# A change to a kernel

A Trainium2 kernel in raw Bass. Each change is traced through the code before it is run; then its result is given, and at the end why.

## The inputs

From the reference program:

~~~python
D_MODEL = 1024
BATCH = 1
SEQ = 1024
DEPTH = 1
GRID_W = 64
CTX_LEN = 256
RET_HEADS = 4
RET_DV = D_MODEL // (2 * RET_HEADS)
RET_DK = RET_DV // 2
HG_HEADS = 4
HG_DV = D_MODEL // (2 * HG_HEADS)
HG_DK = HG_DV
RET_QK_W = RET_HEADS * RET_DK
RET_V_W = RET_HEADS * RET_DV
HG_K_W = HG_HEADS * HG_DK
HG_V_W = HG_HEADS * HG_DV
PROJ_WIDTHS = (RET_QK_W, RET_QK_W, RET_V_W, RET_V_W, HG_K_W, HG_K_W, HG_K_W, HG_V_W, HG_V_W)
PROJ_W = sum(PROJ_WIDTHS)
CHUNK = 64
ROPE_BASE = 10000.0
EPS = 1e-6
N_EXPERTS = 32
TOP_K = 4
D_FF = D_MODEL
SWIGLU_LIMIT = 7.0
SWIGLU_ALPHA = 1.702
MOE_BLOCK = 128
kernel_name = "hybrid_retention_hgrn2_moe_dit"
_drawn_inputs = setup_inputs
def setup_inputs(seed: int = 0) -> dict:
    key = jax.random.key(seed)
    ks = jax.random.split(key, 20)
    f32 = jnp.float32
    sd = D_MODEL ** -0.5
    nrm = lambda k, s: jax.random.normal(k, s, f32)
    return {
        "x": nrm(ks[0], (BATCH, SEQ, D_MODEL)),
        "c": nrm(ks[1], (BATCH, D_MODEL)),
        "ctx": nrm(ks[2], (BATCH, CTX_LEN, D_MODEL)),
        "c_ctx": nrm(ks[3], (D_MODEL,)),
        "w_ada": nrm(ks[4], (DEPTH, D_MODEL, 6 * D_MODEL)) * sd,
        "b_ada": nrm(ks[5], (DEPTH, 6 * D_MODEL)) * 0.02,
        "norm_mix_w": 1.0 + 0.02 * nrm(ks[6], (DEPTH, D_MODEL)),
        "norm_ffn_w": 1.0 + 0.02 * nrm(ks[7], (DEPTH, D_MODEL)),
        "w_in": nrm(ks[8], (DEPTH, D_MODEL, PROJ_W)) * sd,
        "w_out": nrm(ks[9], (DEPTH, D_MODEL, D_MODEL)) * sd,
        "hg_lb": nrm(ks[10], (DEPTH + 1, 2, HG_K_W)) * 0.5,
        "hg_norm_w": 1.0 + 0.02 * nrm(ks[11], (DEPTH, HG_DV)),
        "router_w": nrm(ks[12], (DEPTH, D_MODEL, N_EXPERTS)) * sd,
        "router_b": nrm(ks[13], (DEPTH, N_EXPERTS)) * 0.01,
        "w1": nrm(ks[14], (DEPTH, N_EXPERTS, D_MODEL, 2 * D_FF)) * sd,
        "b1": nrm(ks[15], (DEPTH, N_EXPERTS, 2 * D_FF)) * 0.02,
        "w2": nrm(ks[16], (DEPTH, N_EXPERTS, D_FF, D_MODEL)) * (D_FF ** -0.5),
        "b2": nrm(ks[17], (DEPTH, N_EXPERTS, D_MODEL)) * 0.02,
        "norm_final_w": 1.0 + 0.02 * nrm(ks[18], (D_MODEL,)),
    }
def setup_inputs(seed=0):
    import zlib
    import numpy as np
    out = dict(_drawn_inputs(seed))
    spreads = {}
    factors = {'hg_lb': 2.714,
     'hg_norm_w': 2.982,
     'router_b': 2.855,
     'b1': 6.587,
     'b2': 8.0,
     'norm_final_w': 2.874}
    for name, (base, spread) in spreads.items():
        noise = np.random.default_rng([zlib.crc32(name.encode()), seed]).standard_normal(out[name].shape)
        drawn = base * np.exp(spread * noise) if base else spread * noise
        out[name] = jnp.asarray(drawn.astype(out[name].dtype))
    for name, factor in factors.items():
        out[name] = (out[name] * factor).astype(out[name].dtype)
    return out
~~~

## The kernel

This version passes the check below. Parts that the changes do not touch are left out, as marked.

~~~python
from contextlib import ExitStack
from itertools import accumulate
import numpy as np
import concourse.bass as bass
from concourse import mybir
F32 = mybir.dt.float32
F32R = mybir.dt.float32r
U32 = mybir.dt.uint32
I32 = mybir.dt.int32
ALU = mybir.AluOpType
ACT = mybir.ActivationFunctionType
AX = mybir.AxisListType
P = 128
D = 1024
KT = D // P
CTX, SEQ = 256, 1024
CT, LT = CTX // P, SEQ // P
NT = CT + LT
N = CTX + SEQ
HEADS = 4
RDK = 64
HALF = RDK // 2
ADA = 6 * D
NE = 32
TOPK = 4
EPS = 1e-6
CAP = 256
LIMIT = 7.0
PARTS = SEQ // CAP
UNITS = NE + TOPK * SEQ // CAP
SLOTS = 4
WSLOT = 2048
PIECES, RING = 12, 4
SBUF_TOP = 229344
LEVELS = [64, 32, 16, 8, 4, 2, 1]
# ... lines 36 to 62 left out
    out["experts"] = np.tile(np.arange(NE, dtype=f)[None], (P, 1))
    place = np.arange(NE * SEQ)
    out["empty_lists"] = np.stack([SEQ + place % CAP, 0 * place], 1).astype(f)
    out["spare_rows"] = np.zeros((CAP, D), f)
    e, part = np.arange(NE)[:, None], CAP * np.arange(PARTS)[None]
# ... lines 68 to 72 left out
    def __init__(self, engine, sem, base=0):
        self.engine, self.sem, self.base, self.n = engine, sem, base, 0
    def did(self, ins):
        self.n += 1
        ins.then_inc(self.sem, 1)
        return self.n
    def wait(self, n=None):
        self.engine.wait_ge(self.sem, self.base + (self.n if n is None else n))
    def link(self, ins):
        self.did(ins)
        self.wait()
# ... lines 84 to 86 left out
    def sb(self, name, shape, dt=F32):
        return self.ctx.enter_context(self.nc.sbuf_tensor(name, shape, dt))
    def sb_twice(self, name, shape):
        at = -(-self.nc.sbuf_base // 32) * 32
        x = self.sb(name, shape)
        return x, self.nc.alloc_sbuf_tensor_at(name + "_r", shape, F32R, offset=at)
    def ps(self, name, shape=(P, 512), dt=F32):
        return self.ctx.enter_context(self.nc.psum_tensor(name, list(shape), dt))
    def sem(self, name):
        self.sems.append(self.sem_ctx.enter_context(self.nc.semaphore(name)))
        return self.sems[-1]
# ... lines 98 to 112 left out
        rows = t.sb("rows", [48, P])
# ... lines 114 to 116 left out
        ms = t.sb("ms", [P, NT])
# ... lines 118 to 122 left out
        part = t.sb("part", [P, 2, 512])
# ... lines 124 to 131 left out
        squared = t.sem("squared")
# ... lines 133 to 146 left out
        zeroed = t.sem("mod_zeroed")
# ... lines 148 to 150 left out
        ident = keep["ident"]
# ... lines 152 to 287 left out
    at = h * P + (O_ZF, O_ZB, O_HQ)[i]
# ... lines 289 to 292 left out
def hgrn2(nc, m, dram, keep):
    with ExitStack() as ctx:
# ... lines 295 to 297 left out
        HN = HT * P
# ... lines 299 to 301 left out
        KH = KT // 2
# ... lines 303 to 306 left out
        slots, slots_r, uT, ulo, uhi, ident = keep["slots"], keep["slots_r"], keep["uT"], keep["uT_r"], keep["uhi"], keep["ident"]
        AN = CTX + HN
        at = lambda name, size, offset, dt=F32R: nc.alloc_sbuf_tensor_at(name, [P, size], dt, offset=offset)
# ... lines 310 to 344 left out
        sq = t.sb("h_sq", [P, P])
        ms = t.sb("h_ms", [P, LT])
# ... lines 347 to 367 left out
        ps = [t.ps(f"h_ps{i}") for i in range(4)]
# ... lines 369 to 375 left out
        S = {x: t.sem("h_" + x) for x in names}
        v_out = [t.sem(f"h_v_out{i}") for i in range(4)]
# ... lines 378 to 499 left out
        def _(pe):
# ... lines 501 to 517 left out
            def turned_products(h, i, chunk, a, z):
# ... lines 519 to 523 left out
                hi, lo = Whi[c % 2], Wlo[c % 2]
# ... lines 525 to 695 left out
        def _(act):
# ... lines 697 to 707 left out
            def high_gates(pair):
                act.wait_ge(gw_in[pair], 16)
                act.activation(g_hi[pair][:], g_raw[pair][:], ACT.Copy).then_inc(S["gw_high"], 1)
# ... lines 711 to 971 left out
        def _(v):
# ... lines 973 to 988 left out
            def low_gates(pair):
                v.wait_ge(S["gw_high"], MADE[pair])
                v.tensor_tensor(g_lo[pair][:], g_raw[pair][:], g_hi[pair][:].bitcast(F32), ALU.subtract).then_inc(S["gw_low"], 1)
# ... lines 992 to 1032 left out
            def level(h, half, l):
                lo, hl = half * HN, LEVELS[l]
# ... lines 1035 to 1047 left out
            def states(h, d):
# ... lines 1049 to 1054 left out
                U = lambda i: ups[3 * d + i // 4][:, (i % 4) * P:(i % 4 + 1) * P]
                x, a = state[d], total[:, d, :]
                s.link(v.tensor_copy(x[:, LT, :], U(d)))
                first, order = (0, range(LT - 1)) if d == 0 else (LT - 1, range(LT - 1, 0, -1))
# ... lines 1059 to 1063 left out
            def pick(h, j):
# ... lines 1065 to 1165 left out
def project_retention(nc, m, dram, keep):
    with ExitStack() as ctx:
        t = Machine(nc, ctx).stage(keep)
        KH = KT // 2
        uhi, ulo, slots, slots_r = keep["uhi"], keep["uT_r"], keep["slots"], keep["slots_r"]
        held = t.sb("p_held", [P, 2 * WSLOT])
        whi = keep["early_hi"] + [t.sb("p_whi2", [P, WSLOT], F32R)]
# ... lines 1173 to 1179 left out
        pb = [t.ps(f"p_pb{i}") for i in range(4)]
        prow = t.ps("p_row")
        names = "w_high w_low done taken zeroed row_set ada_added row_summed row_ready row_out b_in trig_in g_sig turned_part turned".split()
        S = {x: t.sem("p_" + x) for x in names}
# ... lines 1184 to 1274 left out
        def _(v):
# ... lines 1276 to 1305 left out
            def rotate(i):
                a = keep["rqk"][:, CT + i, :].rearrange("p (g f d) -> p g f d", g=2 * HEADS, f=2)
                to = keep["rqk"][:, CT + i, :].rearrange("p (h q f d) -> p q h f d", h=HEADS, q=2, f=2)
                four = turns[i % 2]
# ... lines 1310 to 1329 left out
def retention(nc, m, dram, keep):
    with ExitStack() as ctx:
# ... lines 1332 to 1340 left out
        sq = t.sb("r_sq", [P, P])
        ms = [t.sb(f"r_ms{i}", [P, LT]) for i in range(2)]
# ... lines 1343 to 1346 left out
        ps = t.ps("r_ps")
# ... lines 1348 to 1350 left out
        S = {x: t.sem("r_" + x) for x in names}
        o = keep["ret_o"]
        ident = keep["ident"]
        both = lambda h: rqk[:, CT:, h * P:(h + 1) * P]
# ... lines 1355 to 1491 left out
        def _(v):
            c = Steps(v, S["dve"])
            def states(h):
# ... lines 1495 to 1498 left out
                U = lambda b, i: pu[i // 4][b * RDK:(b + 1) * RDK, (i % 4) * P:(i % 4 + 1) * P]
                X = lambda b, j: s_[b * RDK:(b + 1) * RDK, j, :]
                g0, g1 = dcol[0:RDK, h, 4:5], dcol[RDK:, h, 4:5]
# ... lines 1502 to 1511 left out
            def masked(h, g):
# ... lines 1513 to 1515 left out
                v.tensor_tensor(st[h % 2][:, 4 * g:4 * g + 4, :], ps[:].rearrange("p (i n) -> p i n", i=4), decay[:, h].unsqueeze(1).to_broadcast((P, 4, P)), ALU.mult).then_inc(S["st_ready"], 1)
            def finish(h, g):
# ... lines 1518 to 1521 left out
                for j in range(4 * g, 4 * g + 4):
                    v.scalar_tensor_tensor(o[:, h, j, :], po[g][:, (j % 4) * P:(j % 4 + 1) * P], ms[h % 2][:, j:j + 1], gate[:, j, h * P:(h + 1) * P], ALU.mult, ALU.mult).then_inc(S["o_ready"], 1)
# ... lines 1524 to 1534 left out
# ... lines 1535 to 1541 stand in the diff
        rw = t.sb("o_rw", [P, KT, NE])
        rb = t.sb("o_rb", [P, NE])
        earlier = t.sb("o_earlier", [P, P])
        tokens = t.sb("o_tokens", [P, LT])
        experts = t.sb("o_experts", [P, NE])
        base = t.sb("o_base", [P, NE])
        ones = t.sb("o_ones", [P, P])
# ... lines 1549 to 1555 stand in the diff
        warm = t.sb("o_warm", [P, 1])
        vv = [t.sb(f"o_v{j}", [P, D]) for j in range(2)]
# ... lines 1558 to 1560 left out
        top = t.sb("o_top", [P, LT, 8])
        topi = t.sb("o_topi", [P, LT, 8], U32)
        topf = t.sb("o_topf", [P, LT, TOPK])
# ... lines 1564 to 1571 stand in the diff
        dest = t.sb("o_dest", [P, LT * TOPK])
        desti = t.sb("o_desti", [P, LT * TOPK], U32)
# ... lines 1574 to 1576 left out
        mine = t.sb("o_mine", [NE, PARTS, UNITS])
# ... lines 1578 to 1593 stand in the diff
        block = ctx.enter_context(nc.Block())
        NCONST = 8
        @block.sync
# ... lines 1597 to 1603 stand in the diff
            sp.dma_start(fw[:], dram["norm_ffn_w"].to_broadcast((P, D))).then_inc(S["const_in"], 16)
            for i in range(2):
                load(i)
            sp.dma_start(rw[:], dram["router_w"][0].rearrange("(k p) e -> p k e", p=P)).then_inc(S["rw_in"], 16)
            sp.dma_start(rb[:], dram["router_b"].to_broadcast((P, NE))).then_inc(S["const_in"], 16)
            sp.dma_start(tokens[:], dram["tokens"]).then_inc(S["const_in"], 16)
            sp.dma_start(experts[:], dram["experts"]).then_inc(S["const_in"], 16)
            sp.dma_start(iota[:], dram["unit_ids"]).then_inc(S["const_in"], 16)
# ... lines 1612 to 1636 stand in the diff
                if i == 0:
# ... lines 1638 to 1640 left out
                for n in range(2):
                    for k in range(4):
                        src = keep["ret_o"][:, k, i, :] if n == 0 else keep["hg_o"][:, i, k * P:(k + 1) * P]
                        tt = pe.transpose(tb[n][:, k * P:(k + 1) * P], src, ident[:])
                    tt.then_inc(S["m_turned"], 1)
            def project_out(i):
# ... lines 1647 to 1652 stand in the diff
                        pe.wait_ge(S["mlo_ready"], 2 * i + k // 4 + 1)
                    if i == 0 and k % 2 == 0:
                        pe.wait_ge(S["wlo_made"], k // 2 + 1)
                    for n in range(2):
# ... lines 1657 to 1659 left out
                        pe.matmul(out, mhi[i % 2][:, k, :], wlo[k // 2][:, w], start=False, stop=False)
                        mm = pe.matmul(out, mlo[i % 2][:, k, :], whi[k // 2][:, w], start=False, stop=(k == KT - 1))
                mm.then_inc(S["y_done"], 1)
            def project_last(i):
# ... lines 1664 to 1669 stand in the diff
                            pe.wait_ge(S["mlo_ready"], 2 * i + k // 4 + 1)
                        w = slice(k % 2 * D + n * 512, k % 2 * D + (n + 1) * 512)
                        out = py[i % 2][:, n, :]
                        pe.matmul(out, mhi[i % 2][:, k, :], whi[k // 2][:, w], start=(k == 0), stop=False)
# ... lines 1674 to 1676 left out
            def logits(i):
                pe.wait_ge(S["v_ready"], i + 1)
                pe.wait_ge(S["mlo_ready"], 2 * min(LT, i + 3))
                for n in range(2):
                    for k in range(4):
# ... lines 1682 to 1687 stand in the diff
                    mm = pe.matmul(pl[:, 0:NE], vT[:, k, :], rw[:, k, :], start=(k == 0), stop=(k == KT - 1))
                mm.then_inc(S["logits_done"], 1)
            def places(i):
                pe.wait_ge(S["sel_ready"], i + 1)
# ... lines 1692 to 1697 stand in the diff
            keep_warm(12, 1)
            turn_merged(0)
            for i in range(LT):
# ... lines 1701 to 1708 left out
                if i == 0:
                    pe.wait_ge(S["rw_in"], 16)
                    pe.wait_ge(S["late_in"], 16)
# ... lines 1712 to 1725 stand in the diff
            pe.wait_ge(S["unit_step"], 2)
            pe.matmul(pl[0:1, 0:4 * UNITS], ones[0:NE, 0:1], units[:].rearrange("e a u -> e (a u)"), start=True, stop=True).then_inc(S["counted"], 1)
            pe.wait_ge(S["b1_in"], 16)
# ... lines 1729 to 1734 stand in the diff
                for n in range(2):
                    act.wait_ge(S["m_turned"], 2 * i + n + 1)
                    act.activation(mhi[i % 2][:, 4 * n:4 * n + 4, :], tb[n][:].rearrange("p (k n) -> p k n", k=4), ACT.Copy).then_inc(S["mhi_ready"], 1)
            def root(i):
# ... lines 1739 to 1745 stand in the diff
                act.wait_ge(S["top_ready"], i + 1)
                act.activation(ex[:, i, :], ex[:, i, :], ACT.Exp).then_inc(S["exped"], 1)
            def turned_rows(i):
                for n in range(2):
                    act.wait_ge(S["v_turned"], 2 * i + n + 1)
                    act.wait_ge(S["logits_done"], i)
                    act.activation(vT[:, 4 * n:4 * n + 4, :], tb[n][:].rearrange("p (k n) -> p k n", k=4), ACT.Copy).then_inc(S["vT_ready"], 1)
            act.wait_ge(S["set"], 3)
            for j in range(SLOTS):
                act.wait_ge(keep["w_out_in"][j], 16)
# ... lines 1756 to 1762 stand in the diff
                    high_rows(i + 1)
                if i >= 2:
                    exponents(i - 2)
# ... lines 1766 to 1779 stand in the diff
                act.activation(whi[i][:], raw[i][:], ACT.Copy).then_inc(S["first_high"], 1)
            act.wait_ge(S["first_high"], RING - 1)
        @block.vector
        def _(v):
            c = Steps(v, S["dve"])
            def low_rows(i):
                for n in range(2):
                    v.wait_ge(S["mhi_ready"], 2 * i + n + 1)
# ... lines 1788 to 1809 stand in the diff
                        y.then_inc(S["h_ready"], 1)
            def normed(i):
                r, o = ms[i % 2], vv[i % 2]
                v.wait_ge(S["root_ready"], i + 1)
                c.link(v.reciprocal(r[:], r[:]))
# ... lines 1815 to 1821 stand in the diff
                v.tensor_tensor(lg[:, i, :], pl[:, 0:NE], rb[:], ALU.add).then_inc(S["lg_ready"], 1)
                v.wait_ge(S["lg_ready"], i + 1)
                c.link(v.max(out=top[:, i, :], in_=lg[:, i, :]))
                c.did(v.max_index(out=topi[:, i, :], in_max=top[:, i, :], in_values=lg[:, i, :]))
                v.tensor_tensor(ex[:, i, :], top[:, i, 0:TOPK], top[:, i, 0:1].to_broadcast((P, TOPK)), ALU.subtract).then_inc(S["top_ready"], 1)
# ... lines 1827 to 1834 stand in the diff
            def targets(i):
# ... lines 1836 to 1848 stand in the diff
            v.memset(eps[:], EPS).then_inc(S["set"], 1)
            v.memset(yo[:], 0.0).then_inc(S["zeroed"], 1)
            for j in range(SLOTS):
                v.wait_ge(S["whi_made"], j + 1)
# ... lines 1853 to 1858 stand in the diff
            c.link(v.scalar_tensor_tensor(scale[:], scale[:], 1.0, fw[:], ALU.add, ALU.mult))
# ... lines 1860 to 1885 stand in the diff
            begin, begin_all = iota[:, UNITS + 1:UNITS + 1 + PARTS], iota[:, UNITS + 1 + PARTS:]
            v.wait_ge(S["counted"], 1)
            c.link(v.tensor_copy(cnt[:, 0:1], pl[0:NE, 0:1]))
            c.link(v.tensor_tensor(more[:, 1, :], cnt[:, 0:1].to_broadcast((NE, PARTS)), begin, ALU.subtract))
            c.link(v.tensor_scalar(more[:, 0, :], more[:, 1, :], 0.0, None, ALU.is_gt))
            c.link(v.memset(more[0:1, 0, 0:1], 1.0))
            v.tensor_reduce(n_parts[:], more[:, 0, :], AX.X, ALU.add).then_inc(S["unit_step"], 1)
# ... lines 1893 to 1899 left out
            c.link(v.tensor_reduce(keep["own"][0:NE], mine[:].rearrange("e j u -> e u j"), AX.X, ALU.add))
            c.did(v.tensor_scalar(units[:, 0, :], keep["own"][0:NE], ids, None, ALU.mult))
# ... lines 1902 to 1908 left out
            for at in range(NE, P, NE):
                c.did(v.tensor_copy(keep["own"][at:at + NE], keep["own"][0:NE]))
            v.wait_ge(S["counted"], 3)
            v.tensor_copy(keep["units"][:], pl[0:1, 0:4 * UNITS]).then_inc(S["units_done"], 1)
# ... lines 1913 to 1919 stand in the diff
        @block.gpsimd
        def _(g):
            t.clear_stale(g)
            g.wait_ge(keep["emptied"], 32)
            for n in range(LT * TOPK):
                if n % TOPK == 0:
                    g.wait_ge(S["dest_ready"], n // TOPK + 1)
                    g.wait_ge(S["pairs_ready"], n // TOPK + 1)
                g.indirect_dma_start(dram["lists"], bass.IndirectOffsetOnAxis(ap=desti[:, n:n + 1], axis=0),
                                     pairs[:, n // TOPK, n % TOPK, :], None).then_inc(S["scattered"], 16)
            g.wait_ge(S["scattered"], 16 * TOPK * LT)
            g.dma_start(keep["lists"][:], dram["lists"][0:CAP, :].rearrange("(b p) c -> p b c", p=P)).then_inc(keep["lists_in"], 16)
def resident(nc, keep):
    at = SBUF_TOP
# ... lines 1934 to 1936 left out
        keep[name] = nc.alloc_sbuf_tensor_at(name, [P, tiles, HEADS * P], F32, offset=at)
    for name, shape in (("decay", [P, HEADS, P]), ("dcol", [P, HEADS, 5])):
        at -= -(-4 * shape[1] * shape[2] // 32) * 32
        keep[name] = nc.alloc_sbuf_tensor_at(name, shape, F32, offset=at)
    keep["ret_top"] = at
def shared(nc, keep):
    at = SBUF_TOP
    def top(name, shape, dt=F32):
        nonlocal at
        at -= 4 * int(np.prod(shape[1:]))
        return nc.alloc_sbuf_tensor_at(name, shape, dt, offset=at)
# ... lines 1948 to 1954 stand in the diff
# ... lines 1955 to 1962 left out
def experts(nc, m, dram, keep):
    with ExitStack() as ctx:
        t = Machine(nc, ctx).stage(keep)
        NB = CAP // P
        KH = KT // 2
        more = [t.sb_twice(f"e_slot{i}", [P, WSLOT]) for i in range(SLOTS, PIECES)]
# ... lines 1969 to 1975 stand in the diff
        ahi, alo = t.sb("e_ahi", [P, KT, CAP], F32R), t.sb("e_alo", [P, KT, CAP], F32R)
# ... lines 1977 to 1982 left out
        ms, power = t.sb("e_ms", [P, LT + NB]), t.sb("e_power", [P, LT])
# ... lines 1984 to 1994 left out
        S = {n: t.sem("e_" + n) for n in names}
        total_in = [t.sem(f"e_total_in{i}") for i in range(LT)]
        gath = [t.sem(f"e_gath{i}") for i in range(NB)]
        ident, U, own = keep["ident"], keep["units"], keep["own"]
# ... lines 1999 to 2133 left out
        def _(pe):
# ... lines 2135 to 2147 left out
            with pe.Fori(0, n_units) as u:
                cnt = count_of(pe, u)
                base = u * GROUPS + FIRST
                def body(nb):
# ... lines 2152 to 2156 left out
                    def turn_act(hf):
                        g = ACT_GROUP[nb][hf]
# ... lines 2159 to 2166 stand in the diff
                        out = acc[ACC_OF[i // 2]]
# ... lines 2168 to 2172 left out
                        for k in range(KH):
                            w = slice(k * 512, (k + 1) * 512)
                            kk = i % 2 * KH + k
                            mm = three(out[:, b, :], xhi, xlo, kk, slice(b * P, (b + 1) * P), whi[i % RING][:, w], wlo[i][:, w], kk == KT - 1)
                        return mm
                    def turned_products(i, rows):
                        out = by_column(acc[ACC_OF[i // 2]])
                        for c in range(4):
                            for k in range(KH):
                                w = slice(k * 512 + c * P, k * 512 + (c + 1) * P)
                                kk = i % 2 * KH + k
                                first = rows == "high" and i % 2 == 0 and k == 0 and c % 2 == 0
# ... lines 2185 to 2209 left out
                    def down(i, between=None):
                        pe.wait_ge(S["wlo_made"], u * PIECES + (i + 1))
# ... lines 2212 to 2227 stand in the diff
# ... lines 2228 to 2254 left out
        def _(act):
# ... lines 2256 to 2266 left out
            with act.Fori(0, n_units) as u:
                cnt = count_of(act, u)
                base = u * GROUPS + FIRST
                def body(nb):
                    def part(to, k4, b, g):
# ... lines 2272 to 2307 left out
            for i in range(LT):
                act.wait_ge(total_in[i], 16)
                if i:
                    act.wait_ge(S["squared"], i)
                act.activation(square, total[i], ACT.Square, accum_out=ms[:, i:i + 1]).then_inc(S["squared"], 1)
            for b in range(NB):
                act.wait_ge(S["row_added"], b + 1)
                act.wait_ge(S["squared"], LT + b)
                act.activation(square, xg[b][:], ACT.Square, accum_out=ms[:, LT + b:LT + b + 1]).then_inc(S["squared"], 1)
        @block.vector
        def _(v):
            n_units = units_of(v)
            def rest(i, u):
                v.wait_ge(S["whi_made"], u * PIECES + (i + 1))
                v.tensor_tensor(wlo[i % PIECES][:], raw[i % PIECES][:], whi[i % RING][:].bitcast(F32), ALU.subtract).then_inc(S["wlo_made"], 1)
# ... lines 2323 to 2325 left out
            def low_part(to, hi, k4, b, g, count, step):
                v.wait_ge(S["hi_made"], count)
                at = (slice(None), slice(4 * k4, 4 * k4 + 4), slice(b * P, (b + 1) * P))
# ... lines 2329 to 2335 stand in the diff
            v.memset(power[:], -0.5).then_inc(S["power_set"], 1)
            next_index(16)
            pick(0)
# ... lines 2339 to 2343 left out
            with v.Fori(0, n_units) as u:
# ... lines 2345 to 2349 left out
                v.tensor_copy(gate_mid[:], lists[:, :, 1]).then_inc(S["gates_ready"], 1)
                v.tensor_copy(idx_mid[:], idx_next[:]).then_inc(S["mid_ready"], 1)
                def body(nb):
                    def part(to, hi, k4, b, g):
# ... lines 2354 to 2368 left out
                    def gated(hf):
# ... lines 2370 to 2450 left out
def build(nc, dram, stages=99):
    with ExitStack() as ctx:
        m = Machine(nc, ctx)
        dram["ada_rows"] = nc.dram_tensor("ada_rows", [1, 4 * D], F32, kind="Internal").ap()
        dram["v_rows"] = nc.dram_tensor("v_rows", [SEQ, D], F32, kind="Internal").ap()
        dram["sum"] = nc.dram_tensor("sum", [SEQ + CAP, D], F32, kind="Internal").ap()
# ... lines 2457 to 2461 left out
        keep = dict(
# ... lines 2463 to 2466 left out
            ident=m.sb("ident", [P, P]), const_in=m.sem("const_in"),
# ... lines 2468 to 2480 left out
        keep["own"] = m.sb("own", [P, UNITS])
# ... lines 2482 to 2498 left out
    arrays, dram = {}, {}
# ... lines 2500 to 2508 left out
~~~

## The check

Each version is built for the chip and then run in the instruction-level simulator with its race detector on. The run must end, and the outputs must be finite and agree with the reference within bounds. A version can fail by a data race, a semaphore race, a deadlock, NaN or inf, wrong values, a read of memory that it has not written, or a refusal by the build. The simulator fills memory that was never written with NaN and refuses most reads of bytes that still belong to an earlier tile.

## Change 1, to the kernel above

~~~diff
--- before.py
+++ after.py
@@ -1535,7 +1535,7 @@
 def route(nc, m, dram, keep):
     with ExitStack() as ctx:
         t = Machine(nc, ctx).stage(keep)
-        XS = 4
+        XS = 5
         g1 = t.sb("o_g1", [P, D])
         scale, shift = t.sb("o_scale", [P, D]), t.sb("o_shift", [P, D])
         fw = t.sb("o_fw", [P, D])
@@ -1549,7 +1549,7 @@
         x = [t.sb(f"o_x{j}", [P, D]) for j in range(XS)]
         mhi = [t.sb(f"o_mhi{j}", [P, KT, P], F32R) for j in range(2)]
         mlo = [t.sb(f"o_mlo{j}", [P, KT, P], F32R) for j in range(2)]
-        h_ = [t.sb(f"o_h{j}", [P, D]) for j in range(2)]
+        part = t.sb("o_part", [P, D])
         sq = t.sb("o_sq", [P, D])
         ms = [t.sb(f"o_ms{j}", [P, 1]) for j in range(2)]
         eps = t.sb("o_eps", [P, 1])
@@ -1564,8 +1564,13 @@
         ex = t.sb("o_ex", [P, LT, TOPK])
         den = t.sb("o_den", [P, LT])
         pairs = t.sb("o_pairs", [P, LT, TOPK, 2])
-        hot = t.sb("o_hot", [P, LT, TOPK, NE])
-        pick = t.sb("o_pick", [P, LT, TOPK, NE])
+        hot = [t.sb(f"o_hot{j}", [P, TOPK, NE]) for j in range(2)]
+        pick = t.sb("o_pick", [P, TOPK, NE])
+        gated = t.sb("o_gated", [P, TOPK, NE])
+        gate_of = t.sb("o_gate_of", [P, NE])
+        gates4 = [t.sb(f"o_gates4{j}", [P, 4, NE]) for j in range(2)]
+        gT = [t.sb(f"o_gT{j}", [P, P], F32R) for j in range(2)]
+        b2rows = t.sb("o_b2rows", [P, D], F32R)
         sel = t.sb("o_sel", [P, LT, NE])
         seen = t.sb("o_seen", [P, LT + 1, NE])
         place = t.sb("o_place", [P, LT, NE])
@@ -1578,16 +1583,19 @@
         iota = t.sb("o_iota", [NE, UNITS + 1 + 2 * PARTS])
         tb = [t.ps(f"o_tb{i}") for i in range(2)]
         py = [t.ps(f"o_py{j}", [P, 2, 512]) for j in range(2)]
-        pl, pp = t.ps("o_pl"), t.ps("o_pp")
+        small, pb = t.ps("o_small"), t.ps("o_pb")
+        pl, pp, pg = small[:, 0:2 * P], small[:, 2 * P:], pb[:, 0:P]
         names = """rw_in late_in const_in dve set whi_made wlo_made m_turned mhi_ready mlo_ready y_done h_ready squared root_ready v_ready
         v_turned vT_ready logits_done lg_ready top_ready exped sel_ready placed_done pairs_ready
         dest_ready scattered seen_ready counted unit_step units_done
-        zeroed bias_in bias_high bias_ready first_high b1_in b1_turned""".split()
+        zeroed bias_in bias_high bias_ready first_high b1_in b1_turned
+        b2_in b2_scaled b2_high b2_ready gates_ready gates_turned gates_high gates_low shared_done sum_part sum_ready""".split()
         S = {n: t.sem("o_" + n) for n in names}
-        v_out, sum_out = ([t.sem(f"o_{n}{j}") for j in range(2)] for n in ("v_out", "sum_out"))
+        v_out = [t.sem(f"o_v_out{j}") for j in range(2)]
+        sum_out = [t.sem(f"o_sum_out{j}") for j in range(XS)]
         x_in = [t.sem(f"o_x_in{j}") for j in range(XS)]
         ident = keep["ident"]
-        b1rows = x[0][:, 0:4 * P].rearrange("p (t q) -> p t q", t=4)
+        b1rows = part[:, 0:4 * P].rearrange("p (t q) -> p t q", t=4)
         raw, wlo, whi = keep["slots"], keep["slots_r"], keep["whi"]
         yo, bias = keep["yo"], keep["bias"]
         assert nc.sbuf_base <= keep["top"]
@@ -1597,7 +1605,7 @@
         def _(sp):
             def load(i):
                 if i >= XS:
-                    sp.wait_ge(S["h_ready"], i - XS + 1)
+                    sp.wait_ge(sum_out[i % XS], 16 * (i // XS))
                 sp.dma_start(x[i % XS][:], dram["x"][0][i * P:(i + 1) * P, :]).then_inc(x_in[i % XS], 16)
             for n, dst in enumerate((g1, shift, scale)):
                 sp.dma_start(dst[:], dram["ada_rows"][:, n * D:(n + 1) * D].to_broadcast((P, D))).then_inc(S["const_in"], 16)
@@ -1612,25 +1620,33 @@
             sp.dma_start(earlier[:], dram["earlier"]).then_inc(S["late_in"], 16)
             for i in range(2, XS):
                 load(i)
+            for i in range(4):
+                sp.dma_start(vv[0][i * NE:(i + 1) * NE, :], dram["b2"][0]).then_inc(S["b2_in"], 16)
+            sp.dma_start(vv[1][:], dram["ada_rows"][:, 3 * D:].to_broadcast((P, D))).then_inc(S["b2_in"], 16)
             sp.wait_ge(S["zeroed"], 1)
             for i in range(2):
                 sp.dma_start(yo[i * NE:(i + 1) * NE].rearrange("p b n -> p (b n)"), dram["b1"][0]).then_inc(S["bias_in"], 16)
-                sp.dma_start(yo[(i + 2) * NE:(i + 3) * NE, 0, :], dram["b2"][0]).then_inc(S["bias_in"], 16)
+            def store_sum(i):
+                sp.wait_ge(S["sum_ready"], i + 1)
+                sp.dma_start(dram["sum"][i * P:(i + 1) * P, :], x[i % XS][:]).then_inc(sum_out[i % XS], 16)
             for i in range(LT):
-                sp.wait_ge(S["h_ready"], i + 1)
-                sp.dma_start(dram["sum"][i * P:(i + 1) * P, :], h_[i % 2][:]).then_inc(sum_out[i % 2], 16)
-                if i + XS < LT:
-                    load(i + XS)
-                if i == XS:
-                    sp.dma_start(b1rows, dram["b1"][0].rearrange("e (c p) -> (e c) p", p=P).rearrange("(t r) p -> r t p", r=P)).then_inc(S["b1_in"], 16)
                 sp.wait_ge(S["v_ready"], i + 1)
                 sp.dma_start(dram["v_rows"][i * P:(i + 1) * P, :], vv[i % 2][:]).then_inc(v_out[i % 2], 16)
+                if 2 <= i < LT - 1:
+                    store_sum(i - 2)
+                    if i - 2 + XS < LT:
+                        load(i - 2 + XS)
             sp.wait_ge(S["y_done"], LT + 1)
             for i in range(SLOTS):
                 load_piece(sp, dram, keep, raw[i], i, slice(0, 1))
+            sp.wait_ge(S["h_ready"], LT)
+            sp.dma_start(b1rows, dram["b1"][0].rearrange("e (c p) -> (e c) p", p=P).rearrange("(t r) p -> r t p", r=P)).then_inc(S["b1_in"], 16)
+            for i in range(LT - 3, LT):
+                store_sum(i)
             for j in range(2):
                 sp.wait_ge(v_out[j], 16 * LT // 2)
-                sp.wait_ge(sum_out[j], 16 * LT // 2)
+            for j in range(XS):
+                sp.wait_ge(sum_out[j], 16 * ((LT - j + XS - 1) // XS))
         @block.tensor
         def _(pe):
             def turn_merged(i):
@@ -1647,6 +1663,8 @@
                 if i >= 2:
                     pe.wait_ge(S["h_ready"], i - 1)
                 for k in range(KT):
+                    if k in (2, 6) and i >= 3:
+                        shared_rows(i - 3, k // 4)
                     if k == KT // 2 and i >= 2:
                         places(i - 2)
                     if k % 4 == 0:
@@ -1664,6 +1682,8 @@
                 pe.wait_ge(S["h_ready"], i - 1)
                 for n in range(2):
                     for k in range(KT):
+                        if k == KT // 2:
+                            shared_rows(i - 3, n)
                         if (n, k) == (1, 0):
                             places(i - 2)
                         if n == 0 and k % 4 == 0:
@@ -1682,6 +1702,7 @@
                         tt = pe.transpose(tb[n][:, k * P:(k + 1) * P], vv[i % 2][:, (4 * n + k) * P:(4 * n + k + 1) * P], ident[:])
                     tt.then_inc(S["v_turned"], 1)
                 pe.wait_ge(S["lg_ready"], i)
+                pe.wait_ge(S["dest_ready"], i - 1 if i else 0)
                 for k in range(KT):
                     if k % 4 == 0:
                         pe.wait_ge(S["vT_ready"], 2 * i + k // 4 + 1)
@@ -1692,6 +1713,20 @@
                 pe.wait_ge(S["seen_ready"], i + 1)
                 pe.matmul(pp[:, i * NE:(i + 1) * NE], earlier[:], sel[:, i, :], start=True, stop=False)
                 pe.matmul(pp[:, i * NE:(i + 1) * NE], ones[:], seen[:, i, :], start=False, stop=True).then_inc(S["placed_done"], 1)
+            def turn_gates(i):
+                pe.wait_ge(S["gates_ready"], i + 1)
+                pe.wait_ge(S["sum_ready"], i)
+                pe.transpose(pg, gates4[i % 2][:].rearrange("p g e -> p (g e)"), ident[:]).then_inc(S["gates_turned"], 1)
+            def shared_rows(i, n):
+                if n == 0:
+                    pe.wait_ge(S["gates_low"], 2 * i + 2)
+                    if i == 0:
+                        pe.wait_ge(S["b2_ready"], 1)
+                pe.wait_ge(S["sum_part"], i)
+                pe.wait_ge(S["sum_ready"], i)
+                if n == 1:
+                    pe.wait_ge(S["sum_part"], i + 1)
+                pe.matmul(pb[:], gT[i % 2][:], b2rows[:, n * 512:(n + 1) * 512], start=True, stop=True).then_inc(S["shared_done"], 1)
             def keep_warm(n, bank=LT % 2):
                 for _ in range(n):
                     pe.matmul(py[bank][:, 0, 0:P], ident[:], ident[:], start=True, stop=True)
@@ -1712,14 +1747,18 @@
                     pe.wait_ge(S["set"], 2)
                 if i >= 1:
                     logits(i - 1)
+                if i >= 2:
+                    turn_gates(i - 2)
             pe.wait_ge(S["h_ready"], LT - 1)
             keep_warm(7)
             places(LT - 2)
             keep_warm(8)
             logits(LT - 1)
             places(LT - 1)
+            shared_rows(LT - 3, 0)
             pe.wait_ge(S["seen_ready"], 1 + LT)
             pe.wait_ge(S["lg_ready"], LT)
+            pe.wait_ge(S["dest_ready"], LT)
             pe.matmul(pl[0:NE, 0:1], seen[:, LT, :], ones[:, 0:1], start=True, stop=True).then_inc(S["counted"], 1)
             pe.wait_ge(S["unit_step"], 1)
             pe.matmul(pl[0:NE, 0:1], earlier[0:NE, 0:NE], n_parts[:], start=True, stop=True).then_inc(S["counted"], 1)
@@ -1729,6 +1768,13 @@
             for i in range(4):
                 tt = pe.transpose(tb[0][:, i * P:(i + 1) * P], b1rows[:, i, :], ident[:])
             tt.then_inc(S["b1_turned"], 1)
+            shared_rows(LT - 3, 1)
+            turn_gates(LT - 2)
+            shared_rows(LT - 2, 0)
+            shared_rows(LT - 2, 1)
+            turn_gates(LT - 1)
+            shared_rows(LT - 1, 0)
+            shared_rows(LT - 1, 1)
         @block.scalar
         def _(act):
             def high_rows(i):
@@ -1739,7 +1785,7 @@
                 act.wait_ge(S["h_ready"], i + 1)
                 if i:
                     act.wait_ge(S["squared"], i)
-                act.activation(sq[:], h_[i % 2][:], ACT.Square, accum_out=ms[i % 2][:]).then_inc(S["squared"], 1)
+                act.activation(sq[:], x[i % XS][:], ACT.Square, accum_out=ms[i % 2][:]).then_inc(S["squared"], 1)
                 act.wait_ge(S["squared"], i + 1)
                 act.activation(ms[i % 2][:], ms[i % 2][:], ACT.Sqrt, scale=1.0 / D, bias=eps[:]).then_inc(S["root_ready"], 1)
             def exponents(i):
@@ -1756,7 +1802,15 @@
                 act.activation(whi[j][:], raw[j][:], ACT.Copy).then_inc(S["whi_made"], 1)
                 if j == 0:
                     high_rows(0)
+            act.wait_ge(S["b2_scaled"], 1)
+            act.activation(b2rows[:], vv[0][:], ACT.Copy).then_inc(S["b2_high"], 1)
+            def high_gates(i):
+                act.wait_ge(S["gates_turned"], i + 1)
+                act.wait_ge(S["shared_done"], 2 * max(0, i - 1))
+                act.activation(gT[i % 2][:], pg, ACT.Copy).then_inc(S["gates_high"], 1)
             for i in range(LT):
+                if i >= 3:
+                    high_gates(i - 3)
                 if i:
                     root(i - 1)
                 if i + 1 < LT:
@@ -1766,14 +1820,17 @@
                 if i == LT - 1:
                     act.activation(warm[:], eps[:], ACT.Sqrt)
                 if i == 2:
-                    act.wait_ge(S["bias_in"], 16 * 4)
+                    act.wait_ge(S["bias_in"], 16 * 2)
                     act.activation(bias[:], yo[:].rearrange("p b n -> p (b n)"), ACT.Copy).then_inc(S["bias_high"], 1)
                 if i:
                     turned_rows(i - 1)
+            high_gates(LT - 3)
             root(LT - 1)
             exponents(LT - 2)
             turned_rows(LT - 1)
             exponents(LT - 1)
+            high_gates(LT - 2)
+            high_gates(LT - 1)
             act.wait_ge(S["y_done"], LT + 1)
             for i in range(RING - 1):
                 act.wait_ge(keep["w_in"][i], 16)
@@ -1788,22 +1845,22 @@
                     at = (slice(None), slice(4 * n, 4 * n + 4), slice(None))
                     v.tensor_tensor(mlo[i % 2][at], tb[n][:].rearrange("p (k n) -> p k n", k=4), mhi[i % 2][at].bitcast(F32), ALU.subtract).then_inc(S["mlo_ready"], 1)
             def residual(i):
-                h = h_[i % 2]
+                h = x[i % XS]
                 v.wait_ge(S["y_done"], i + 1)
-                if i >= 2:
-                    v.wait_ge(sum_out[i % 2], 16 * (i // 2))
                 v.wait_ge(x_in[i % XS], 16 * (i // XS + 1))
-                c.link(v.tensor_tensor(h[:], py[i % 2][:].rearrange("p a n -> p (a n)"), g1[:], ALU.mult))
-                v.tensor_tensor(h[:], h[:], x[i % XS][:], ALU.add).then_inc(S["h_ready"], 1)
+                if i:
+                    v.wait_ge(S["h_ready"], i)
+                c.link(v.tensor_tensor(part[:], py[i % 2][:].rearrange("p a n -> p (a n)"), g1[:], ALU.mult))
+                v.tensor_tensor(h[:], part[:], h[:], ALU.add).then_inc(S["h_ready"], 1)
             def residual_last(i):
-                h = h_[i % 2]
-                v.wait_ge(sum_out[i % 2], 16 * (i // 2))
+                h = x[i % XS]
                 v.wait_ge(x_in[i % XS], 16 * (i // XS + 1))
+                v.wait_ge(S["h_ready"], i)
                 for n in range(2):
                     at = slice(n * 512, (n + 1) * 512)
                     v.wait_ge(S["y_done"], i + n + 1)
-                    c.link(v.tensor_tensor(h[:, at], py[i % 2][:, n, :], g1[:, at], ALU.mult))
-                    y = v.tensor_tensor(h[:, at], h[:, at], x[i % XS][:, at], ALU.add)
+                    c.link(v.tensor_tensor(part[:, at], py[i % 2][:, n, :], g1[:, at], ALU.mult))
+                    y = v.tensor_tensor(h[:, at], part[:, at], h[:, at], ALU.add)
                     if n == 0:
                         c.link(y)
                     else:
@@ -1815,7 +1872,9 @@
                 if i >= 2:
                     v.wait_ge(v_out[i % 2], 16 * (i // 2))
                     v.wait_ge(S["v_turned"], 2 * (i - 1))
-                c.link(v.scalar_tensor_tensor(o[:], h_[i % 2][:], r[:], scale[:], ALU.mult, ALU.mult))
+                else:
+                    v.wait_ge(S["b2_ready"], 1)
+                c.link(v.scalar_tensor_tensor(o[:], x[i % XS][:], r[:], scale[:], ALU.mult, ALU.mult))
                 v.tensor_tensor(o[:], o[:], shift[:], ALU.add).then_inc(S["v_ready"], 1)
             def choose(i):
                 v.wait_ge(S["logits_done"], i + 1)
@@ -1827,8 +1886,8 @@
                 c.wait()
                 c.link(v.tensor_copy(topf[:, i, :], topi[:, i, 0:TOPK]))
                 shape = (P, TOPK, NE)
-                c.link(v.tensor_tensor(hot[:, i], experts[:].unsqueeze(1).to_broadcast(shape), topf[:, i, :].unsqueeze(2).to_broadcast(shape), ALU.is_equal))
-                v.tensor_reduce(sel[:, i, :], hot[:, i].rearrange("p k e -> p e k"), AX.X, ALU.add).then_inc(S["sel_ready"], 1)
+                c.link(v.tensor_tensor(hot[i % 2][:], experts[:].unsqueeze(1).to_broadcast(shape), topf[:, i, :].unsqueeze(2).to_broadcast(shape), ALU.is_equal))
+                v.tensor_reduce(sel[:, i, :], hot[i % 2][:].rearrange("p k e -> p e k"), AX.X, ALU.add).then_inc(S["sel_ready"], 1)
                 v.wait_ge(S["sel_ready"], i + 1)
                 v.wait_ge(S["seen_ready"], i + 1)
                 v.tensor_tensor(seen[:, i + 1, :], seen[:, i, :], sel[:, i, :], ALU.add).then_inc(S["seen_ready"], 1)
@@ -1836,13 +1895,31 @@
                 four = slice(i * TOPK, (i + 1) * TOPK)
                 v.wait_ge(S["placed_done"], i + 1)
                 c.link(v.tensor_tensor(place[:, i, :], pp[:, i * NE:(i + 1) * NE], base[:], ALU.add))
-                c.link(v.tensor_tensor(pick[:, i], hot[:, i], place[:, i, :].unsqueeze(1).to_broadcast((P, TOPK, NE)), ALU.mult))
-                c.link(v.tensor_reduce(dest[:, four], pick[:, i], AX.X, ALU.add))
+                c.link(v.tensor_tensor(pick[:], hot[i % 2][:], place[:, i, :].unsqueeze(1).to_broadcast((P, TOPK, NE)), ALU.mult))
+                c.link(v.tensor_reduce(dest[:, four], pick[:], AX.X, ALU.add))
                 v.tensor_copy(desti[:, four], dest[:, four]).then_inc(S["dest_ready"], 1)
                 v.wait_ge(S["exped"], i + 1)
                 c.link(v.tensor_reduce(den[:, i:i + 1], ex[:, i, :], AX.X, ALU.add))
                 c.link(v.reciprocal(den[:, i:i + 1], den[:, i:i + 1]))
                 v.tensor_scalar(pairs[:, i, :, 1], ex[:, i, :], den[:, i:i + 1], None, ALU.mult).then_inc(S["pairs_ready"], 1)
+            def gates_by_expert(i):
+                v.wait_ge(S["pairs_ready"], i + 1)
+                c.link(v.tensor_tensor(gated[:], hot[i % 2][:], pairs[:, i, :, 1].unsqueeze(2).to_broadcast((P, TOPK, NE)), ALU.mult))
+                c.link(v.tensor_reduce(gate_of[:], gated[:].rearrange("p k e -> p e k"), AX.X, ALU.add))
+                if i >= 2:
+                    v.wait_ge(S["gates_turned"], i - 1)
+                v.tensor_copy(gates4[i % 2][:], gate_of[:].unsqueeze(1).to_broadcast((P, 4, NE))).then_inc(S["gates_ready"], 1)
+            def low_gates(i):
+                v.wait_ge(S["gates_high"], i + 1)
+                for at in (NE, 3 * NE):
+                    v.tensor_tensor(gT[i % 2][at:at + NE], pg[at:at + NE], gT[i % 2][at:at + NE].bitcast(F32), ALU.subtract).then_inc(S["gates_low"], 1)
+            def add_shared(i, n):
+                at = slice(n * 512, (n + 1) * 512)
+                v.wait_ge(S["shared_done"], 2 * i + n + 1)
+                if n == 0:
+                    v.wait_ge(S["squared"], i + 1)
+                    v.wait_ge(S["v_ready"], i + 1)
+                v.tensor_tensor(x[i % XS][:, at], pb[:], x[i % XS][:, at], ALU.add).then_inc(S["sum_ready" if n else "sum_part"], 1)
             v.memset(ones[:], 1.0).then_inc(S["set"], 1)
             v.memset(seen[:, 0, :], 0.0).then_inc(S["seen_ready"], 1)
             v.memset(den[:], 0.0).then_inc(S["set"], 1)
@@ -1853,6 +1930,11 @@
                 v.tensor_tensor(wlo[j][:], raw[j][:], whi[j][:].bitcast(F32), ALU.subtract).then_inc(S["wlo_made"], 1)
                 if j == 0:
                     low_rows(0)
+            v.wait_ge(S["b2_in"], 16 * 5)
+            v.tensor_tensor(vv[0][:], vv[0][:], vv[1][:], ALU.mult).then_inc(S["b2_scaled"], 1)
+            v.wait_ge(S["b2_high"], 1)
+            v.wait_ge(S["b2_scaled"], 1)
+            v.tensor_tensor(b2rows[2 * NE:], vv[0][2 * NE:], b2rows[2 * NE:].bitcast(F32), ALU.subtract).then_inc(S["b2_ready"], 1)
             v.wait_ge(S["const_in"], 16 * NCONST)
             c.did(v.tensor_scalar(base[:], experts[:], float(SEQ), None, ALU.mult))
             c.did(v.tensor_copy(pairs[:, :, :, 0], tokens[:].unsqueeze(2).to_broadcast((P, LT, TOPK))))
@@ -1860,26 +1942,32 @@
             for i in range(LT):
                 if i:
                     residual(i - 1)
+                if i >= 3:
+                    low_gates(i - 3)
                 if i >= 2:
                     choose(i - 2)
                 if i + 1 < LT:
                     low_rows(i + 1)
+                if i >= 3:
+                    add_shared(i - 3, 0)
                 if i:
                     normed(i - 1)
                 if i >= 2:
                     targets(i - 2)
+                    gates_by_expert(i - 2)
+                if i >= 3:
+                    add_shared(i - 3, 1)
                 if i == 2:
                     v.wait_ge(S["bias_high"], 1)
-                if i in (2, 3):
-                    rows = slice((2 * i - 3) * NE, (2 * i - 2) * NE)
+                    rows = slice(NE, 2 * NE)
                     v.tensor_tensor(bias[rows], yo[rows].rearrange("p b n -> p (b n)"), bias[rows].bitcast(F32), ALU.subtract).then_inc(S["bias_ready"], 1)
                 if i == 4:
-                    for one_hot in keep["pick"]:
-                        c.did(v.memset(one_hot[:].bitcast(F32), 0.0))
+                    c.did(v.memset(keep["pick"][:].bitcast(F32), 0.0))
             residual_last(LT - 1)
             choose(LT - 2)
             normed(LT - 1)
             targets(LT - 2)
+            low_gates(LT - 3)
             choose(LT - 1)
             targets(LT - 1)
             ids = iota[:, UNITS:UNITS + 1]
@@ -1913,7 +2001,15 @@
             v.wait_ge(S["units_done"], 1)
             v.tensor_scalar(keep["units"][:, 2 * UNITS + 1:2 * UNITS + 2], pl[0:1, 2 * UNITS:2 * UNITS + 1], -1.0, None, ALU.add).then_inc(S["units_done"], 1)
             v.wait_ge(S["units_done"], 2)
-            v.wait_ge(S["bias_ready"], 2)
+            for i in (LT - 2, LT - 1):
+                gates_by_expert(i)
+            for n in range(2):
+                add_shared(LT - 3, n)
+            for i in (LT - 2, LT - 1):
+                low_gates(i)
+                for n in range(2):
+                    add_shared(i, n)
+            v.wait_ge(S["bias_ready"], 1)
             v.wait_ge(S["b1_turned"], 1)
             c.link(v.tensor_copy(keep["b1T"][:], tb[0][:].rearrange("p (e c) -> p c e", c=2 * KT)))
             c.link(v.tensor_scalar(keep["b1T"][:, KT:, :], keep["b1T"][:, KT:, :], 1.0, None, ALU.add))
@@ -1948,7 +2044,7 @@
     keep["whi"] = [top(f"whi{i}", [P, WSLOT], F32R) for i in range(RING)]
     keep["yo"] = top("yo", [P, CAP // P, D])
     keep["bias"] = top("bias", [P, 2 * D], F32R)
-    keep["pick"] = [top(f"pick{i}", [P, P], F32R) for i in (1, 2)]
+    keep["pick"] = top("pick", [P, P], F32R)
     keep["top"] = at
 def load_piece(sp, dram, keep, raw, i, e):
     w = (dram["w1"] if i < 8 else dram["w2"])[0][e, :, :].rearrange("a (k p) n -> p (a k) n", p=P)
@@ -1969,7 +2065,7 @@
         raw = keep["slots"] + [x[0] for x in more]
         wlo = keep["slots_r"] + [x[1] for x in more]
         whi, yo, bias = keep["whi"], keep["yo"], keep["bias"]
-        pick1, pick2 = keep["pick"]
+        pick1 = keep["pick"]
         w_in = keep["w_in"]
         lists, lists_in = keep["lists"], keep["lists_in"]
         xhi, xlo = t.sb("e_xhi", [P, KT, CAP], F32R), t.sb("e_xlo", [P, KT, CAP], F32R)
@@ -2159,8 +2255,8 @@
                         pe.wait_ge(S["act_ready"], u * 2 + (hf + 1))
                         bank_free(g)
                         turn(lin[:, 0, :], 0, g % 2).then_inc(S["turned"], TURN_STEP[nb][g])
-                    def three(out, hi, lo, k, c, wh, wl, last):
-                        pe.matmul(out, hi[:, k, c], wh, start=False, stop=False)
+                    def three(out, hi, lo, k, c, wh, wl, last, first=False):
+                        pe.matmul(out, hi[:, k, c], wh, start=first, stop=False)
                         pe.matmul(out, hi[:, k, c], wl, start=False, stop=False)
                         return pe.matmul(out, lo[:, k, c], wh, start=False, stop=last)
                     def products(i, b):
@@ -2212,16 +2308,14 @@
                         for j in range(2):
                             out = acc[Y_ACC[j]]
                             for b in range(nb):
-                                if i == 8:
-                                    pe.matmul(out[:, b, :], pick2[:], bias[:, j * 512:(j + 1) * 512], start=True, stop=False)
                                 for k in range(2):
                                     w = slice(k * D + j * 512, k * D + (j + 1) * 512)
                                     kk = 2 * (i - 8) + k
-                                    mm = three(out[:, b, :], ahi, alo, kk, slice(b * P, (b + 1) * P), whi[i % RING][:, w], wlo[i][:, w], kk == KT - 1)
+                                    mm = three(out[:, b, :], ahi, alo, kk, slice(b * P, (b + 1) * P), whi[i % RING][:, w], wlo[i][:, w], kk == KT - 1, kk == 0)
                             if j == 0 and between:
                                 between()
                         mm.then_inc(S["piece_done"], 1)
-                    pe.wait_ge(S["pick_ready"], u * 2 + 2)
+                    pe.wait_ge(S["pick_ready"], u + 1)
                     if nb == 2:
                         pe.wait_ge(gath[1], u * 16 + 16)
                         for r in range(2):
@@ -2329,7 +2423,6 @@
                 v.tensor_tensor(to[at], tb[g % 2][:].rearrange("p (k n) -> p k n", k=4), hi[at].bitcast(F32), ALU.subtract).then_inc(S["lo_made"], step)
             def pick(u):
                 v.tensor_copy(pick1[0:2 * NE], own[0:2 * NE, bass.ds(u, 1)].to_broadcast((2 * NE, P))).then_inc(S["pick_ready"], 1)
-                v.tensor_copy(pick2[2 * NE:], own[2 * NE:, bass.ds(u, 1)].to_broadcast((2 * NE, P))).then_inc(S["pick_ready"], 1)
                 v.tensor_copy(bcol[:], keep["b1T"][:, :, bass.ds(expert_of(v, u), 1)].rearrange("p c e -> p (c e)")).then_inc(S["bcol_ready"], 1)
             for x in xg:
                 v.memset(x[:], 0.0).then_inc(S["set"], 1)
~~~

### Trace

1. Hunks in order.
- `XS` goes from 4 to 5; `h_` is replaced by `part`, and the residual now lands in `x[i % XS]`.
- `hot` becomes two slots; new `gated`, `gate_of`, `gates4`, `gT`, `b2rows`.
- PSUM: `pl = small[:, 0:256]` and `pp = small[:, 256:]` share one bank; `pg = pb[:, 0:P]` lies in new bank `pb`. `sum_out` has five semaphores; `b1rows` views `part`.
- Sync: loads wait on `sum_out`; `b2` goes into `vv[0]`, the gate row into `vv[1]`; `store_sum`; the `b1rows` load moves to the tail.
- PE: `shared_rows`, `turn_gates`, new `dest_ready` waits, tail calls.
- ACT: `root` reads `x`; `b2rows` copy; `high_gates`; `bias_in` waits for 32.
- DVE: `residual`, `normed`, `gates_by_expert`, `low_gates`, `add_shared`, `b2` scaling, tail.
- Experts: `pick2` and its matmul go; `start` moves to `kk == 0`; `pick_ready` counts one per unit.

2. PSUM space. `tb` 2 banks, `py` 4, `small` 1, `pb` 1: 8, as before. `pp[:, i*32:(i+1)*32]` ends at column 256 of its 256. SBUF gains `x[4]` and `b2rows` (4 KiB each), loses one `h_` net, and `hot`/`pick` shrink from 8 KiB to about 4 KiB with the new small tiles; growth is small and the total cannot be formed.

3. Bank `small`. The Trainium skill, PSUM — Partial Sum Buffer, states that two engines on one bank and quadrant at once collide even on disjoint columns. The lines calling `project_out` and `turn_merged` (1701 to 1708) are left out. The printed PE order is `places(i-2)` in trip i, then `logits(i-1)`, then `places(i-1)` in trip i+1.
- `logits(j)` writes `pl` after `lg_ready >= j` and `dest_ready >= j-1`. So `choose(j-1)` has read `pl` and `targets(j-2)` has read `pp`. `targets(j-1)` follows `places(j-1)`, and DVE order in trip j+1 is `normed(j)`, `targets(j-1)`. `logits(j)` waits `v_ready >= j+1`, given by `normed(j)`.

4. That last fact needs numbers. Take j = 1. PE trip 2: `places(0)` increments `placed_done` to 1, then `logits(1)` waits `v_ready >= 2`, `lg_ready >= 1`, `dest_ready >= 0` (`i - 1 if i else 0`). DVE trip 2: `choose(0)`, `low_rows(3)`, `normed(1)` (`v_ready` = 2), `targets(0)`. `targets(0)` waits `placed_done >= 1` and reads `pp[:, 0:32]`. Is that read ordered with the matmuls of `logits(1)` into `pl[:, 0:NE]`? `dest_ready` reaches 1 only in `targets(0)`, and `logits(1)` asks for 0. Its other waits are `mlo_ready`, met by `low_rows` before `normed(1)`, and `vT_ready`, raised by `turned_rows(1)` on ACT. `turned_rows(1)` waits `v_turned` and `logits_done >= 1`, both from PE. The ACT calls ahead of it are `root(1)` (`h_ready`), `high_rows(3)`, `exponents(0)` (`top_ready`) and the `bias_in` copy; none follows `targets(0)`. In the other direction the `pp` read of `targets(0)` waits only `placed_done`, which precedes `logits(1)`. No printed line orders the pair: a PE write and a DVE read of bank `small`, all four quadrants.

5. Middle and last trips. `logits(4)` waits `dest_ready >= 3`, covering `targets(2)`, while `targets(3)` runs right after `normed(4)`. In the tail, `logits(7)` waits 6, covering `targets(5)`; DVE runs `normed(7)`, `targets(6)` after `places(6)`. The count is one short on every trip. In practice the DVE read usually finishes before the transposes and ACT copies do, but no semaphore says so. In the passing code `pl` and `pp` were separate banks, so the pair did not exist.

6. `places(i)` against `choose`. `places(i)` waits `sel_ready >= i+1`, later on DVE than the `pl` read of `choose(i)` (linked by the `lg_ready` wait). `choose(i+1)` waits `logits_done >= i+2`, a matmul issued after `places(i)`. `places(i)` against `targets(i-1)`: the `pp` read is linked before `choose(i)`. Each `start=True` clears bits only of finished groups. Closed.

7. Bank `pb`. PE trip i, for i = 3 to 6: `shared_rows(i-3,0)` at k = 2, `(i-3,1)` at k = 6, then `turn_gates(i-2)`; in trip 7 the two stand at k = 4 of n = 0 and of n = 1.
- `turn_gates(j)` waits `sum_ready >= j`, so `add_shared(j-1,1)` has read `pb`.
- `high_gates(j)` reads `pg`; `low_gates(j)` waits `gates_high`; `shared_rows(j,0)` waits `gates_low >= 2j+2`, both reads done.
- `shared_rows(j,1)` waits `sum_part >= j+1`. `add_shared(j,n)` waits `shared_done >= 2j+n+1`.
- `gT[j%2]` reuse: `shared_done >= 2(j-1)` covers `shared_rows(j-2,1)`.
The bank is passed in sequence.

8. Deadlock in trip 3? PE `shared_rows(0,1)` at k = 6 needs `add_shared(0,0)`. On DVE that follows `residual(2)`, `low_gates(0)`, `choose(1)`, `low_rows(4)`. `low_rows(4)` needs `high_rows(4)` and `turn_merged(4)`; whether `turn_merged(i+1)` precedes `project_out(i)` is in the left-out lines. `places(i-2)` at k = 4 needs only `choose`, which precedes `low_rows`, so the passing code does not settle it. ACT's `high_gates(0)` heads trip 3 and needs `turn_gates(0)` from PE trip 2, after `gates_by_expert(0)` in DVE trip 2, which is reachable.

9. Tail on PE. `shared_rows(5,0)` needs `low_gates(5)`, placed after `targets(6)`; `high_gates(5)` needs `turn_gates(5)` from trip 7. `shared_rows(5,1)` needs `add_shared(5,0)`, after `counted` 3, which PE issues earlier, and PE's `b1_in` wait needs `h_ready >= 8`. `gates_by_expert(7)` waits `gates_turned >= 6`, met by `turn_gates(5)`. `hot[0]` still holds tile 6 and `hot[1]` tile 7, since `gates_by_expert(5)` ran in trip 7. No cycle among printed lines.

10. `x` slots. `store_sum(0..4)` run in trips 2 to 6, with `load(5..7)` after the first three; `load(5)` waits `sum_out[0] >= 16`. `store_sum(5..7)` follow. Final counts: j = 0,1,2 give (8-j+4)//5 = 2, j = 3,4 give 1, matching tiles {0,5}, {1,6}, {2,7}, {3}, {4}. `add_shared` waits `squared` and `v_ready` before overwriting `x`.

11. `vv`, `b2rows`, `part`. Five DMAs make `b2_in` 80. `normed(0)` and `normed(1)` wait `b2_ready`, which follows `b2_high`. `part` reuse waits `h_ready >= i`; the `b1rows` load waits `h_ready >= 8`. `low_gates` and the `b2rows` subtraction have inputs on matching partitions. Rows give hi·hi, lo·hi, hi·lo, lo·lo, the full product. `yo` rows 64 to 127 stay zero from the memset.

12. Experts. `three(..., kk == 0)` starts once per `(j, b)`; `out[:, b, :]` is 512 columns wide, a bank of its own. One `pick_ready` increment per unit matches `u + 1`. Whether the output stage still adds the gated `b2` consistently lies in left-out lines.

13. Weighing. The unordered pair of steps 4 and 5 stands on printed lines and is met in trip 2, ahead of the trip 3 ordering left open in step 8. The forecast is a PSUM bank conflict on `small` between `logits(1)` and `targets(0)`, reported as a data race.

Verdict before the run: it fails with a data race (chance of passing: 14 in 100).

### Result

The version failed with a data race.

~~~text
PsumBankConflict: PSUM bank conflict (core 0): PE WRITE(o_small) and the earlier DVE READ(o_small) both use PSUM bank 6, partitions 0-31, and nothing orders them: the earlier instruction is DVE instruction #856 and engine PE is only synchronized with DVE instructions through #855.
Prior Instruction I-8870 : DVE TensorTensor wait:S[o_placed_done]>=1 out=[dt.float32@o_place_set:[[256, 128], [1, 32]]] in=[dt.float32@o_small_set+256:[[512, 128], [1, 32]], dt.float32@o_base_set:[[32, 128], [1, 32]]] op=AluOpType.add  update:S[o_dve]++1
Current Instruction I-8022 :  PE Matmult wait:S[o_vT_ready]>=3 out=[dt.float32@o_small_set:[[512, 128], [1, 32]]] in=[dt.float32@o_rw_set:[[256, 128], [1, 32]], dt.float32@o_vT_set:[[1024, 128], [1, 128]]] start_tensor_calc=True stop_tensor_calc=False tile_size=(128, 128) tile_position=(0, 0) 
~~~

## Trying a fix

Steps 4 and 5 found this fault. The reported `o_small` write is `logits(1)`, waiting `o_vT_ready` >= 3; DVE #856 is the `pp` read in `targets(0)`, waiting `o_placed_done` >= 1. The added `dest_ready` wait counts one too few and must cover `targets(i-1)`.

~~~diff
--- before.py
+++ after.py
@@ -1703,5 +1703,5 @@
                     tt.then_inc(S["v_turned"], 1)
                 pe.wait_ge(S["lg_ready"], i)
-                pe.wait_ge(S["dest_ready"], i - 1 if i else 0)
+                pe.wait_ge(S["dest_ready"], i)
                 for k in range(KT):
                     if k % 4 == 0:
~~~

Now `logits(i)` starts its `pl` matmuls only after `targets(i-1)` has finished reading `pp`. `places(i-1)` is issued earlier on PE, and `dest_ready` rises before `targets` waits for `exped`, so the higher count adds no cycle, in the tail either. `places` against `choose` was already closed. No space changes. The main risk is the trip 3 order of step 8, which rests on left-out lines, or another fault hidden so far. Chance of passing: 80 in 100.

The patched version passed the check.

The pass confirms that the higher count orders the pair and, in the simulator, that the trip 3 order does not deadlock; the patched version was not run on a chip. The patch cures the fault. It gives up the overlap of the logits matmuls with the previous tile's target computation, a little past the `pp` read: after the add that reads `pp`, `dest_ready` rises only after one multiply, one reduce and a copy. No other printed place shows the slip.

## Why change 1 failed

The Trainium skill, PSUM — Partial Sum Buffer, decides it: two engines are kept apart by bank and quadrant, not by address. Before the change `t.ps("o_pl")` and `t.ps("o_pp")` were separate banks, so the pair needed no wait.

A chip is exposed too. By that page an overlap raises a collision error and gives the reader mostly wrong data.

The trace in hindsight. Steps 3 to 5 decided it, and step 4 named the pair that the run reported.

Step 5 overstates with "one short on every trip". `logits(0)` needs 0 and waits 0, so the count is short for i = 1 to 7. Its remark that the read "usually finishes" first is a guess, not run.

Step 3's PE order rested on the left-out call of `project_out`, and so did the fix's statement that `places(i-1)` is issued earlier on PE.

The patched version differs from the failing one only in that wait. Its pass settles, in the simulator, the deadlock doubt of step 8 and the `b2` doubt of step 12.

To carry over. When two PSUM tensors are merged into column ranges of one bank, list every PE, DVE and ACT access, read or write, of either range. Where two engines share a quadrant of the bank, check with real trip numbers that their accesses are ordered, and that each wait covers the latest access to the other range, not the one a trip earlier.
